# Feature-major input and output through direct DMA, with the layer-0 modulation slabs deferred into the attention loop

A Trainium2 kernel in raw Bass for eight cores, reviewed for correctness before it was run.

## The reference

~~~python
import jax, jax.numpy as jnp
from jax import lax
import numpy as np
D_MODEL = 1024
BATCH = 16
SEQ = 256
DEPTH = 2
DEC_BATCH = 4
DEC_SEQ = 2048
PAST_LEN = 512
GRID_W = 64
N_HEADS = 8
N_KV_HEADS = 2
HEAD_DIM = 64
GQA_GROUP = N_HEADS // N_KV_HEADS
ATTN_WIDTH = N_HEADS * HEAD_DIM
KV_WIDTH = N_KV_HEADS * HEAD_DIM
WINDOW = 128
BLOCK = 128
ROPE_BASE = 10000.0
CONV_WIDTH = 512
CHUNK = 128
GMLP_WIDTH = 1024
GMLP_GROUPS = 8
GMLP_GROUP_DIM = GMLP_WIDTH // GMLP_GROUPS
D_FF = 2816
EPS = 1e-6
NEG_INF = -1e30
N_EVEN = (DEPTH + 1) // 2
N_ODD = DEPTH // 2
N_ATTN_LAYERS = N_EVEN
EVEN_IN_WIDTH = ATTN_WIDTH + 2 * KV_WIDTH + 3 * CONV_WIDTH
kernel_name = 'hybrid_prefix_diffusion_step'
def rms_norm(x, g):
    xf = x.astype(jnp.float32)
    y = xf * lax.rsqrt(jnp.mean(xf * xf, axis=-1, keepdims=True) + EPS)
    return (y * g.astype(jnp.float32)).astype(x.dtype)
def dwconv3(x, w):
    xp = jnp.pad(x, ((0, 0), (1, 1), (0, 0)))
    return xp[:, :-2] * w[0] + xp[:, 1:-1] * w[1] + xp[:, 2:] * w[2]
def grid_angles(n_tokens):
    rows = n_tokens // GRID_W
    row = jnp.repeat(jnp.arange(rows), GRID_W).astype(jnp.float32)
    col = jnp.tile(jnp.arange(GRID_W), rows).astype(jnp.float32)
    n_freq = HEAD_DIM // 4
    inv = ROPE_BASE ** (-jnp.arange(n_freq, dtype=jnp.float32) / n_freq)
    return row[:, None] * inv, col[:, None] * inv
def rope_half(x, ang):
    n = ang.shape[-1]
    cos = jnp.cos(ang)[None, :, None, :]
    sin = jnp.sin(ang)[None, :, None, :]
    x1 = x[..., :n].astype(jnp.float32)
    x2 = x[..., n:].astype(jnp.float32)
    return jnp.concatenate([x1 * cos - x2 * sin, x2 * cos + x1 * sin], axis=-1).astype(x.dtype)
def axial_rope(x, row_ang, col_ang):
    half = HEAD_DIM // 2
    return jnp.concatenate([rope_half(x[..., :half], row_ang), rope_half(x[..., half:], col_ang)], axis=-1)
def ctx_self_attention(q, k, v, sink):
    B, S = q.shape[0], q.shape[1]
    nb = S // BLOCK
    qb = jnp.moveaxis(q.reshape(B, nb, BLOCK, N_KV_HEADS, GQA_GROUP, HEAD_DIM), 1, 0)
    sink_b = sink.astype(jnp.float32).reshape(1, N_KV_HEADS, GQA_GROUP, 1, 1)
    scale = HEAD_DIM ** -0.5
    def one_block(qi):
        s = jnp.einsum('bqhgd,bkhd->bhgqk', qi, k).astype(jnp.float32) * scale
        s = jnp.concatenate([jnp.broadcast_to(sink_b, s.shape[:-1] + (1,)), s], axis=-1)
        p = jax.nn.softmax(s, axis=-1)[..., 1:].astype(v.dtype)
        return jnp.einsum('bhgqk,bkhd->bqhgd', p, v)
    o = lax.map(one_block, qb)
    return jnp.moveaxis(o, 0, 1).reshape(B, S, ATTN_WIDTH)
def latent_window_attention(q, k, v, kc, vc, sink):
    B, L = q.shape[0], q.shape[1]
    nb = L // BLOCK
    scale = HEAD_DIM ** -0.5
    qb = q.reshape(B, nb, BLOCK, N_KV_HEADS, GQA_GROUP, HEAD_DIM)
    pad = ((0, 0), (BLOCK, BLOCK), (0, 0), (0, 0))
    idx = jnp.arange(nb)[:, None] * BLOCK + jnp.arange(3 * BLOCK)[None, :]
    kw = jnp.pad(k, pad)[:, idx]
    vw = jnp.pad(v, pad)[:, idx]
    qpos = jnp.arange(nb)[:, None, None] * BLOCK + jnp.arange(BLOCK)[None, :, None]
    kpos = idx[:, None, :] - BLOCK
    valid = (jnp.abs(qpos - kpos) <= WINDOW) & (kpos >= 0) & (kpos < L)
    s_loc = jnp.einsum('bnqhgd,bnkhd->bnhgqk', qb, kw).astype(jnp.float32) * scale
    s_loc = jnp.where(valid[None, :, None, None], s_loc, NEG_INF)
    s_ctx = jnp.einsum('bnqhgd,bkhd->bnhgqk', qb, kc).astype(jnp.float32) * scale
    sink_b = jnp.broadcast_to(sink.astype(jnp.float32).reshape(1, 1, N_KV_HEADS, GQA_GROUP, 1, 1),
                              s_loc.shape[:-1] + (1,))
    p = jax.nn.softmax(jnp.concatenate([sink_b, s_loc, s_ctx], axis=-1), axis=-1)
    p_loc = p[..., 1:1 + 3 * BLOCK].astype(v.dtype)
    p_ctx = p[..., 1 + 3 * BLOCK:].astype(v.dtype)
    o = (jnp.einsum('bnhgqk,bnkhd->bnqhgd', p_loc, vw)
         + jnp.einsum('bnhgqk,bkhd->bnqhgd', p_ctx, vc))
    return o.reshape(B, L, ATTN_WIDTH)
def even_projections(h, w_in, q_g, k_g):
    B, T = h.shape[0], h.shape[1]
    z = h @ w_in
    cuts = np.cumsum([ATTN_WIDTH, KV_WIDTH, KV_WIDTH, CONV_WIDTH, CONV_WIDTH]).tolist()
    q, k, v, b_gate, c_gate, hv = jnp.split(z, cuts, axis=-1)
    q = rms_norm(q.reshape(B, T, N_HEADS, HEAD_DIM), q_g)
    k = rms_norm(k.reshape(B, T, N_KV_HEADS, HEAD_DIM), k_g)
    v = v.reshape(B, T, N_KV_HEADS, HEAD_DIM)
    return q, k, v, b_gate, c_gate, hv
def short_conv(b_gate, c_gate, hv, w):
    return b_gate * dwconv3(c_gate * hv, w)
def gmlp_mixer(h, w_in, v_g, w_s, b_s, w_out):
    B, T = h.shape[0], h.shape[1]
    nc = T // CHUNK
    u, v = jnp.split(jax.nn.gelu(h @ w_in), 2, axis=-1)
    v = rms_norm(v, v_g).reshape(B, nc, CHUNK, GMLP_GROUPS, GMLP_GROUP_DIM)
    s = jnp.einsum('gts,bnsgc->bntgc', w_s, v) + b_s.T[:, :, None]
    return (u * s.reshape(B, T, GMLP_WIDTH)) @ w_out
def conv_ffn(h, w_up, conv_w, w_down):
    z = dwconv3(h @ w_up, conv_w)
    g, val = jnp.split(z, 2, axis=-1)
    return (jax.nn.silu(g) * val) @ w_down
def adaln(cond, w, b):
    m = jax.nn.silu(cond) @ w + b
    return [t[:, None, :] for t in jnp.split(m, 6, axis=-1)]
def modulate(x, g, shift, scale):
    return rms_norm(x, g) * (1 + scale) + shift
def setup_inputs(seed: int = 0) -> dict:
    key = jax.random.key(seed)
    ks = jax.random.split(key, 24)
    def nrm(k, shape, scale):
        return jax.random.normal(k, shape, jnp.float32) * scale
    D = D_MODEL
    return {
        'x_prompt': nrm(ks[0], (BATCH, SEQ, D), 1.0),
        'x_sample': nrm(ks[1], (DEC_BATCH, DEC_SEQ, D), 1.0),
        'cache_k': nrm(ks[2], (DEC_BATCH, N_ATTN_LAYERS, PAST_LEN, N_KV_HEADS, HEAD_DIM), 1.0),
        'cache_v': nrm(ks[3], (DEC_BATCH, N_ATTN_LAYERS, PAST_LEN, N_KV_HEADS, HEAD_DIM), 1.0),
        'c': nrm(ks[4], (DEC_BATCH, D), 1.0),
        'c_ctx': nrm(ks[5], (D,), 1.0),
        'ada_w': nrm(ks[6], (DEPTH, D, 6 * D), 0.5 * D ** -0.5),
        'ada_b': nrm(ks[7], (DEPTH, 6 * D), 0.02),
        'norm_mix_g': 1.0 + nrm(ks[8], (DEPTH, D), 0.05),
        'norm_ffn_g': 1.0 + nrm(ks[9], (DEPTH, D), 0.05),
        'w_in_even': nrm(ks[10], (N_EVEN, D, EVEN_IN_WIDTH), D ** -0.5),
        'q_norm_g': 1.0 + nrm(ks[11], (N_EVEN, HEAD_DIM), 0.05),
        'k_norm_g': 1.0 + nrm(ks[12], (N_EVEN, HEAD_DIM), 0.05),
        'sink_logit': nrm(ks[13], (N_EVEN, N_HEADS), 0.5),
        'short_conv_w': nrm(ks[14], (N_EVEN, 3, CONV_WIDTH), 3 ** -0.5),
        'w_out_even': nrm(ks[15], (N_EVEN, ATTN_WIDTH + CONV_WIDTH, D), (ATTN_WIDTH + CONV_WIDTH) ** -0.5),
        'w_in_odd': nrm(ks[16], (N_ODD, D, 2 * GMLP_WIDTH), D ** -0.5),
        'gmlp_norm_g': 1.0 + nrm(ks[17], (N_ODD, GMLP_WIDTH), 0.05),
        'w_spatial': nrm(ks[18], (N_ODD, GMLP_GROUPS, CHUNK, CHUNK), 0.5 * CHUNK ** -0.5),
        'b_spatial': 1.0 + nrm(ks[19], (N_ODD, GMLP_GROUPS, CHUNK), 0.1),
        'w_out_odd': nrm(ks[20], (N_ODD, GMLP_WIDTH, D), GMLP_WIDTH ** -0.5),
        'w_up': nrm(ks[21], (DEPTH, D, 2 * D_FF), D ** -0.5),
        'ffn_conv_w': nrm(ks[22], (DEPTH, 3, 2 * D_FF), 3 ** -0.5),
        'w_down': nrm(ks[23], (DEPTH, D_FF, D), D_FF ** -0.5),
    }
def reference(x_prompt, x_sample, cache_k, cache_v, c, c_ctx, ada_w, ada_b, norm_mix_g, norm_ffn_g,
              w_in_even, q_norm_g, k_norm_g, sink_logit, short_conv_w, w_out_even,
              w_in_odd, gmlp_norm_g, w_spatial, b_spatial, w_out_odd, w_up, ffn_conv_w, w_down):
    row_ang, col_ang = grid_angles(x_sample.shape[1])
    cond_ctx = c_ctx[None, :]
    xp, xs = x_prompt, x_sample
    new_k, new_v = [], []
    for l in range(DEPTH):
        shp, scp, gtp, shp2, scp2, gtp2 = adaln(cond_ctx, ada_w[l], ada_b[l])
        shs, scs, gts, shs2, scs2, gts2 = adaln(c, ada_w[l], ada_b[l])
        hp = modulate(xp, norm_mix_g[l], shp, scp)
        hs = modulate(xs, norm_mix_g[l], shs, scs)
        if l % 2 == 0:
            e = l // 2
            qp, kp, vp, bp, cp, up = even_projections(hp, w_in_even[e], q_norm_g[e], k_norm_g[e])
            mix_p = jnp.concatenate([ctx_self_attention(qp, kp, vp, sink_logit[e]),
                                     short_conv(bp, cp, up, short_conv_w[e])], axis=-1) @ w_out_even[e]
            new_k.append(kp)
            new_v.append(vp)
            qs, ks_, vs, bs, cs, us = even_projections(hs, w_in_even[e], q_norm_g[e], k_norm_g[e])
            qs = axial_rope(qs, row_ang, col_ang)
            ks_ = axial_rope(ks_, row_ang, col_ang)
            attn_s = latent_window_attention(qs, ks_, vs, cache_k[:, e], cache_v[:, e], sink_logit[e])
            mix_s = jnp.concatenate([attn_s, short_conv(bs, cs, us, short_conv_w[e])], axis=-1) @ w_out_even[e]
        else:
            o = l // 2
            mix_p = gmlp_mixer(hp, w_in_odd[o], gmlp_norm_g[o], w_spatial[o], b_spatial[o], w_out_odd[o])
            mix_s = gmlp_mixer(hs, w_in_odd[o], gmlp_norm_g[o], w_spatial[o], b_spatial[o], w_out_odd[o])
        xp = xp + gtp * mix_p
        xs = xs + gts * mix_s
        xp = xp + gtp2 * conv_ffn(modulate(xp, norm_ffn_g[l], shp2, scp2), w_up[l], ffn_conv_w[l], w_down[l])
        xs = xs + gts2 * conv_ffn(modulate(xs, norm_ffn_g[l], shs2, scs2), w_up[l], ffn_conv_w[l], w_down[l])
    new_cache_k = jnp.stack(new_k, axis=1)
    new_cache_v = jnp.stack(new_v, axis=1)
    return (xp, xs, new_cache_k, new_cache_v)
~~~

## The kernel before

This version passed the check below.

Parts that the change does not touch are left out, as marked.

~~~python
import math
from contextlib import ExitStack
import numpy as np
import concourse.bass as bass
import concourse.mybir as mybir
from concourse.bass_utils import run_bass_kernel_spmd
F32 = mybir.dt.float32
BF16 = mybir.dt.bfloat16
AF = mybir.ActivationFunctionType
ALU = mybir.AluOpType
ENGINES = ("pe", "act", "dve", "pool", "sp")
class Acc:
    __slots__ = ("ap", "name", "box")
    def __init__(self, ap, name, box):
        self.ap = ap
        self.name = name
        self.box = box
class T:
    def __init__(self, handle, name, shape, psum=False):
        self.h = handle
        self.name = name
        self.shape = tuple(shape)
        self.psum = psum
    def __getitem__(self, idx):
# ... lines 25 to 42 left out
        return Acc(self.h[idx], self.name, tuple(box))
    def whole(self):
        return self[tuple(slice(None) for _ in self.shape)]
def reg(acc_like, ap):
    return Acc(ap, acc_like.name, acc_like.box)
def dram(ap):
    return Acc(ap, "dram:", None)
def _overlap(b1, b2):
# ... lines 51 to 71 left out
class Prog:
# ... lines 73 to 91 left out
    def add(self, eng, emit, reads=(), writes=(), is_dma=False):
# ... lines 93 to 124 left out
        return op
    def mm(self, out, lhsT, rhs, start=True, stop=True):
        return self.add("pe", lambda e: e.matmul(out.ap, lhsT.ap, rhs.ap, start=start, stop=stop),
                        reads=[lhsT, rhs], writes=[out])
    def transpose(self, out, in_, ident):
        return self.add("pe", lambda e: e.transpose(out.ap, in_.ap, ident.ap),
                        reads=[in_, ident], writes=[out])
# ... lines 132 to 165 left out
    def stt(self, eng, out, in0, scalar, in1, op0, op1):
# ... lines 167 to 171 left out
        return self.add(eng, lambda e: e.scalar_tensor_tensor(out.ap, in0.ap, sc, in1.ap, op0, op1),
                        reads=reads, writes=[out])
    def copy(self, eng, out, in_):
        if eng == "act":
            return self.add(eng, lambda e: e.copy(out.ap, in_.ap), reads=[in_], writes=[out])
# ... lines 177 to 179 left out
    def memset(self, eng, out, val):
        return self.add(eng, lambda e: e.memset(out.ap, val), writes=[out])
    def dma(self, q, out, in_, final=False):
        op = self.add(q, lambda e: e.dma_start(out.ap, in_.ap), reads=[in_], writes=[out], is_dma=True)
        if final:
# ... lines 185 to 280 left out
D = 1024
KC = 8
NS_IN = 1281
NS_QA = 1280
# ... lines 285 to 288 left out
NPR = 256
EPS = 1e-6
DFF = 2816
NFC = 22
class Seg:
    def __init__(self, name, xc0, hc0, n, cond, vb0):
        self.name = name
        self.xc0 = xc0
# ... lines 297 to 300 left out
SEG_S = Seg("s", 0, 1, NS_IN, 0, 0)
SEG_P0 = Seg("p0", NS_IN, NS_IN + 3, NPR, 1, 11)
SEG_P1 = Seg("p1", NS_IN + NPR, NS_IN + 3 + NPR + 2, NPR, 1, 13)
SEGS = [SEG_S, SEG_P0, SEG_P1]
XC = NS_IN + 2 * NPR
HC = NS_IN + 2 + 2 * (NPR + 2)
NVB = 15
SLOT_G = (0, 2, 1, 3)
def split(n, maxw):
# ... lines 310 to 314 left out
    for i in range(k):
        w = base + (1 if i < rem else 0)
        out.append((t, t + w))
        t += w
    return out
def seg_tiles(ranges, maxw):
    out = []
    for seg, n in ranges:
        for (a, b) in split(n, maxw):
            out.append((seg, a, b))
    return out
def build(stop_after=None):
    nc = bass.Bass("TRN2", target_bir_lowering=False)
    def din(name, shape):
        return nc.dram_tensor(name, list(shape), F32, kind="ExternalInput")
    def dout(name, shape):
        return nc.dram_tensor(name, list(shape), F32, kind="ExternalOutput")
    d_xs = din("xs", [NS_IN, D])
    d_xp = din("xp", [2 * NPR, D])
    d_ck = din("ck", [512, 128])
    d_cv = din("cv", [512, 128])
    d_cond = din("cond", [128, KC, 2])
    d_adaw = din("ada_w", [2, D, 6 * D])
    d_adab = din("ada_bT", [128, 2, 48])
    d_gmix = din("gmixT", [128, 2, KC])
    d_gffn = din("gffnT", [128, 2, KC])
    d_win_e = din("w_in_even", [D, 2304])
    d_wout_e = din("w_out_even", [D, D])
    d_win_o = din("w_in_odd", [D, 2048])
    d_wout_o = din("w_out_odd", [D, D])
    d_wup = din("w_up", [2, D, 2 * DFF])
    d_wdn = din("w_down", [2, DFF, D])
    d_qk = din("qkg", [128, 2])
    d_sink = din("sink4", [4, 2, 64])
    d_sind = din("slotind", [4, 512])
    d_scw = din("scw", [128, 4, 3])
    d_fcw = din("fcw", [128, 2, 2 * NFC, 3])
    d_gvn = din("gvn_b", [128, D])
    d_wst = din("w_sT", [128, 8, 128])
    d_bsp = din("bsp", [128, 8, 128])
    d_cos = din("cos", [128, NS_IN])
    d_sin = din("sin", [128, NS_IN])
    d_cst = din("consts", [128, 4, 128])
    d_msk = din("masks", [128, 2, 512])
    d_ys = dout("ys", [NS_F1, D])
    d_yp = dout("yp", [2 * NPR, D])
    d_nk = dout("nk", [2 * NPR, 128])
    d_nv = dout("nv", [2 * NPR, 128])
    P = Prog(nc)
    es = ExitStack()
    with es:
        def sb(name, shape, dt=F32, stack=es):
            return T(stack.enter_context(nc.sbuf_tensor("sb_" + name, list(shape), dt)), "sb_" + name, shape)
        sems = {}
        for e in ("pe", "act", "dve", "pool"):
            sems[e] = es.enter_context(nc.semaphore("s_" + e))
        for e, n in (("sp", 12), ("pool", 8)):
            sems["dma_" + e] = [es.enter_context(nc.semaphore(f"d_{e}{i}")) for i in range(n)]
# ... lines 373 to 375 left out
        @contextmanager
        def phase():
            st_ = ExitStack()
            try:
# ... lines 380 to 384 left out
        banks = [T(es.enter_context(nc.psum_tensor(f"ps_b{i}", [128, 512], F32)), f"ps_b{i}", [128, 512], psum=True)
                 for i in range(8)]
        bank_rr = [0]
        def bank(lo=0, hi=8):
            i = lo + bank_rr[0] % (hi - lo)
            bank_rr[0] += 1
# ... lines 391 to 411 left out
        tmpa = [sb(f"tmpa{i}", [128, 512]) for i in range(2)]
        ws_state = {"i": 0, "pref": {}}
        def w_issue(key, src_fn, ncols_list):
            buf = wslab[ws_state["i"] % 2]
            ws_state["i"] += 1
            off = 0
            for (c0, c1) in ncols_list:
                w = c1 - c0
                P.dma("pool", buf[:, :, off:off + w], dram(src_fn(c0, c1)))
                off += w
            ws_state["pref"][key] = buf
            return buf
        def w_get(key, src_fn, cols):
            if key in ws_state["pref"]:
                return ws_state["pref"].pop(key)
            b = w_issue(key, src_fn, cols)
            ws_state["pref"].pop(key)
            return b
        def src_2d(dt_, rows_pat="(k p) c -> p k c"):
            apv = dt_.ap().rearrange(rows_pat, p=128)
            return lambda c0, c1: apv[:, :, c0:c1]
        def src_3d(dt_, l):
            apv = dt_.ap()[l].rearrange("(k p) c -> p k c", p=128)
            return lambda c0, c1: apv[:, :, c0:c1]
        P.memset("dve", hT.whole(), 0.0)
        P.memset("dve", epst.whole(), EPS)
        for (t_, d_) in ((ident, d_cst.ap()[:, 0, :]), (cond, d_cond.ap()), (adab, d_adab.ap()), (gmix, d_gmix.ap()),
                         (gffn, d_gffn.ap()), (qkg, d_qk.ap()), (scw, d_scw.ap()), (fcw, d_fcw.ap())):
            P.dma("sp", t_.whole(), dram(d_))
        P.dma("pool", ones_bf.whole(), dram(d_cst.ap()[:, 1, :]))
        P.dma("pool", bones_bf.whole(), dram(d_cst.ap()[:, 2, :]))
        P.dma("pool", rmat_bf.whole(), dram(d_cst.ap()[:, 3, :]))
        P.dma("pool", ident_bf.whole(), dram(d_cst.ap()[:, 0, :]))
        P.ts("dve", qkg[:, 0:1], qkg[:, 0:1], 0.125, None, ALU.mult)
        P.act(scb.whole(), cond.whole(), AF.Silu)
        def ada_slab(l, m, slab, mb=None):
            if mb is None:
                mb = bank()
            for fc in range(KC):
                col = fc * 2
                for k in range(KC):
                    P.mm(mb[:, col:col + 2], slab[:, k, fc * 128:(fc + 1) * 128], scb[:, k, :],
                         start=(k == 0), stop=(k == KC - 1))
            for j in range(2):
                src = reg(mb[:, :], mb.h[:, 0:16].rearrange("p (c j) -> p c j", j=2)[:, :, j])
                P.tt("dve", modv[:, l, m * KC:(m + 1) * KC, j], src, adab[:, l, m * KC:(m + 1) * KC], ALU.add)
        def ada_gmod(l):
            for which, gt in ((0, gmix), (1, gffn)):
                for j in range(2):
                    sc = modv[:, l, (1 + 3 * which) * KC:(2 + 3 * which) * KC, j]
                    P.stt("dve", gmod[:, l, which, :, j], sc, 1.0, gt[:, l, :], ALU.add, ALU.mult)
        rstd_main = rstd
        tmpa_main = tmpa
        def mod_ap(l, m, k, j):
            return modv[:, l, m * KC + k:m * KC + k + 1, j]
        def norm_mod(l, which, ranges, sq, sq2=None, rstd2=None, tmp2=None):
            tl = seg_tiles(ranges, 384)
            piped = sq2 is not None
            def bufs(i):
                if piped and i % 2 == 1:
                    return sq2, rstd2, tmp2
                return sq, rstd_main, tmpa_main
            def stage_a(i):
                seg, t0, t1 = tl[i]
                sq_, rstd_, _ = bufs(i)
                n = t1 - t0
                xc = seg.xc0 + t0
                P.act(sq_[:, :, 0:n], xT[:, :, xc:xc + n], AF.Square)
                b = bank()
                for k in range(KC):
                    P.mm(b[:, 0:n], ones_bf[:, :], sq_[:, k, 0:n], start=(k == 0), stop=(k == KC - 1))
# ... lines 483 to 500 left out
            else:
                stage_a(0)
                for i in range(len(tl)):
                    if i + 1 < len(tl):
                        stage_a(i + 1)
                    stage_b(i)
        def norm_mod_batched(l, which, ranges, sqs, rstd_all, tmps, part="both"):
            tl = seg_tiles(ranges, 384)
            assert len(tl) <= 8
# ... lines 510 to 527 left out
            for i, (seg, t0, t1) in enumerate(tl if part != "stats" else []):
# ... lines 529 to 533 left out
                for k in range(KC):
# ... lines 535 to 539 left out
                    else:
                        P.tt("pool", tm[:, 0:n], xT[:, k, xc:xc + n], rs, ALU.mult)
                        P.ts("dve", hT[:, k, hc:hc + n], tm[:, 0:n], gmod[:, l, which, k:k + 1, j],
                             mod_ap(l, 3 * which, k, j), ALU.mult, ALU.add)
        def out_proj_residual(slab, srcT, ranges, l, gate_m, src_is_h=False):
            tl = seg_tiles(ranges, 512)
            for o in range(KC):
# ... lines 547 to 556 left out
        def ffn(l, ranges_out, wdn_bufs, actT, tmpf):
# ... lines 558 to 569 left out
            for si, st in enumerate(sts):
# ... lines 571 to 590 left out
                for s in range(nslab):
# ... lines 592 to 599 left out
                    for jj in range(j1 - j0):
                        j = j0 + jj
                        for ti, (seg, t0, t1) in enumerate(st):
# ... lines 603 to 622 left out
                            P.stt("dve", tv[:, 0:n], bv[:, 2:n + 2], fcw[:, l, NFC + j, 2:3], tv[:, 0:n], ALU.mult, ALU.add)
                            if pending is not None:
                                stage_b(pending)
                            pending = (tg, tv, sg, n, j, offs[ti])
                stage_b(pending)
                for s in range(4):
                    wb = wdn_bufs[s % 2]
                    if s >= 2:
                        P.dma("pool", wb.whole(), dram(dn_ap[:, :, 256 * s:256 * (s + 1)]))
                    for oo in range(2):
                        o = 2 * s + oo
                        for ti, (seg, t0, t1) in enumerate(st):
                            n = t1 - t0
                            xc = seg.xc0 + t0
                            b = bank()
                            for k in range(NFC):
                                P.mm(b[:, 0:n], wb[:, k, oo * 128:(oo + 1) * 128], actT[:, k, offs[ti]:offs[ti] + n],
                                     start=(k == 0), stop=(k == NFC - 1))
                            P.stt("dve", xT[:, o, xc:xc + n], b[:, 0:n], mod_ap(l, 5, o, seg.cond),
                                  xT[:, o, xc:xc + n], ALU.mult, ALU.add)
        with phase() as ph:
            xst = [sb(f"xst{i}", [128, D], stack=ph) for i in range(2)]
            n0_sq = [sb(f"sqb0{i}", [128, KC, 384], BF16, stack=ph) for i in range(2)]
            n0_rstd = sb("rstdall0m", [128, XC], stack=ph)
            n0_tmp = [sb(f"tmpn0m_{i}", [128, 512], stack=ph) for i in range(2)]
            n0_rng = [(SEG_S, NS_IN), (SEG_P0, NPR), (SEG_P1, NPR)]
            xblocks = []
            for seg, dsrc in ((SEG_S, d_xs), (SEG_P0, d_xp), (SEG_P1, d_xp)):
                roff = NPR if seg is SEG_P1 else 0
                for (t0, t1) in split_blocks(seg.n):
                    xblocks.append((seg, dsrc, roff, t0, t1))
            def load_block(bi):
                seg, dsrc, roff, t0, t1 = xblocks[bi]
                nt = t1 - t0
                st = xst[bi % 2]
                P.dma("sp", st[0:nt, :], dram(dsrc.ap()[roff + t0:roff + t1, :]))
                for half in range(2):
                    b = bank()
                    for kk in range(4):
                        k = half * 4 + kk
                        P.transpose(b[:, kk * 128:kk * 128 + nt], st[0:nt, k * 128:(k + 1) * 128], ident[0:nt, 0:nt])
                    src = reg(b[:, :], b.h[:, :].rearrange("p (a c) -> p a c", a=4)[:, :, 0:nt])
                    dst = xT[:, half * 4:half * 4 + 4, seg.xc0 + t0:seg.xc0 + t1]
                    P.copy("act" if half == 0 else "dve", dst, src)
            w_issue(("ada", 0, 0), src_3d(d_adaw, 0), [(0, D)])
            w_issue(("ada", 0, 1), src_3d(d_adaw, 0), [(D, 2 * D)])
            nb_ = len(xblocks)
            done_ = 0
            for m in range(6):
                upto = min(nb_, (nb_ * (m + 1) + 3) // 4)
                while done_ < upto:
                    load_block(done_)
                    done_ += 1
                slab = w_get(("ada", 0, m), src_3d(d_adaw, 0), [(m * D, (m + 1) * D)])
                ada_slab(0, m, slab)
                if m + 2 < 6:
                    w_issue(("ada", 0, m + 2), src_3d(d_adaw, 0), [((m + 2) * D, (m + 3) * D)])
                elif m == 4:
                    w_issue(("win_e", 0), src_2d(d_win_e), [(0, 768)])
                if m == 3:
                    assert done_ == nb_
                    norm_mod_batched(0, 0, n0_rng, n0_sq, n0_rstd, None, part="stats")
            assert done_ == nb_
            ada_gmod(0)
            norm_mod_batched(0, 0, n0_rng, n0_sq, n0_rstd, tmpa_main + n0_tmp, part="apply")
        def l0_body():
          if stop_after != "load":
            with phase() as ph:
                mixT = sb("mixT", [128, KC, XC], BF16, stack=ph)
                KTd = sb("KTd", [128, 2, XC], BF16, stack=ph)
                Vtok = sb("Vtok", [128, NVB, 2, 128], BF16, stack=ph)
                KcTd = sb("KcTd", [128, 2, 512], BF16, stack=ph)
                Vc = sb("Vc", [128, 4, 2, 128], BF16, stack=ph)
                PT = [sb(f"PT{i}", [128, 512], BF16, stack=ph) for i in range(3)]
                masks = sb("masks", [128, 2, 512], BF16, stack=ph)
                cosT = sb("cosT", [128, NS_IN], BF16, stack=ph)
                sinT = sb("sinT", [128, NS_IN], BF16, stack=ph)
                sink4 = sb("sink4", [4, 2, 64], stack=ph)
                zo4 = sb("zo4", [4, 2, 128], BF16, stack=ph)
                sind = sb("sind", [4, 512], BF16, stack=ph)
                knf = sb("knf", [128, 2 * NPR], stack=ph)
                tq = [sb(f"tq{i}", [128, 512], stack=ph) for i in range(4)]
                qnb = sb("qnb", [128, 512], BF16, stack=ph)
# ... lines 706 to 720 left out
                P.act(zo4[:, :, 64:128], sink4.whole(), AF.Exp)
                P.memset("pool", Vtok.whole(), 1.0)
                P.memset("pool", Vc.whole(), 1.0)
                if True:
                    cst = tq[0]
                    cdup = tq[1]
                    for h_ in range(2):
                        P.dma("pool", Vc[:, :, h_, 0:64],
                              dram(d_cv.ap().rearrange("(b p) c -> p b c", p=128)[:, :, h_ * 64:(h_ + 1) * 64]))
                    P.dma("sp", reg(cst[:, :], cst.h[:, :].rearrange("p (b c) -> p b c", b=4)),
                          dram(d_ck.ap().rearrange("(b p) c -> p b c", p=128)))
                    for cb in range(4):
                        for h in range(2):
                            P.copy("dve", cdup[:, h * 128:h * 128 + 64], cst[:, cb * 128 + h * 64:cb * 128 + (h + 1) * 64])
                            P.copy("act", cdup[:, h * 128 + 64:h * 128 + 128], cst[:, cb * 128 + h * 64:cb * 128 + (h + 1) * 64])
                        b = bank()
                        for h in range(2):
                            P.transpose(b[:, h * 128:(h + 1) * 128], cdup[:, h * 128:(h + 1) * 128], ident[:, :])
                        for h in range(2):
                            P.copy("dve" if h == 0 else "act", KcTd[:, h, cb * 128:(cb + 1) * 128], b[:, h * 128:(h + 1) * 128])
                if stop_after == "l0a":
                    raise _Stop()
                src_e = src_2d(d_win_e)
                slabA = w_get(("win_e", 0), src_e, [(0, 768)])
                w_issue(("win_e", 1), src_e, [(768, 1024), (1280, 1536), (1792, 2048)])
                in_tiles = seg_tiles([(SEG_S, NS_IN), (SEG_P0, NPR), (SEG_P1, NPR)], 510)
                def qk_norm_a(bz, n, si_):
                    sq_ = qnb if si_ == 0 else qnb2
                    P.act(sq_[:, 0:n], bz[:, 0:n], AF.Square)
                    b2 = bank()
                    P.mm(b2[:, 0:n], bones_bf[:, :], sq_[:, 0:n])
                    return b2
                def qk_norm_b(bz, b2, n, gcol, dst_f, si_):
                    rs_ = rstd if si_ == 0 else rstdq
                    P.act(rs_[:, 0:n], b2[:, 0:n], AF.Ln, bias=epst[:, 0:1], scale=1.0 / 64)
                    P.act(rs_[:, 0:n], rs_[:, 0:n], AF.Exp, scale=-0.5)
                    P.stt("dve", dst_f[:, 0:n], bz[:, 0:n], qkg[:, gcol:gcol + 1], rs_[:, 0:n], ALU.mult, ALU.mult)
                def rope(src_f, n, t0, dst):
                    qb_, t2_, t3_ = (qb16, tq[2], tq[3]) if rope_it[0] % 2 == 0 else (qb16b, tq2b, tq3b)
                    rope_it[0] += 1
                    P.copy("act", qb_[:, 0:n], src_f[:, 0:n])
                    b3 = bank()
                    P.mm(b3[:, 0:n], rmat_bf[:, :], qb_[:, 0:n])
                    P.tt("pool", t2_[:, 0:n], src_f[:, 0:n], cosT[:, t0:t0 + n], ALU.mult)
                    P.tt("dve", t3_[:, 0:n], b3[:, 0:n], sinT[:, t0:t0 + n], ALU.mult)
                    P.tt("pool", dst, t2_[:, 0:n], t3_[:, 0:n], ALU.add)
                for (seg, t0, t1) in in_tiles:
                    n = t1 - t0
# ... lines 769 to 807 left out
                for seg in SEGS:
                    for bi, (t0, t1) in enumerate(split_blocks(seg.n)):
# ... lines 810 to 812 left out
                        for k in range(KC):
                            P.mm(bz[0:nt, 0:128], hT[:, k, hc:hc + nt], slabA[:, k, 640:768],
                                 start=(k == 0), stop=(k == KC - 1))
                        P.copy("act", Vtok[0:nt, seg.vb0 + bi, :, 0:64],
                               reg(bz[0:nt, 0:128], bz.h[0:nt, 0:128].rearrange("p (h d) -> p h d", h=2)))
                        if seg is not SEG_S:
                            pb = seg.vb0 - 11 + bi
                            P.copy("dve", tq[3][0:nt, pb * 128:(pb + 1) * 128], bz[0:nt, 0:128])
                P.dma("sp", dram(d_nv.ap().rearrange("(b p) c -> p b c", p=128)),
                      reg(tq[3][:, :], tq[3].h[:, :].rearrange("p (b c) -> p b c", b=4)), final=True)
                if True:
                    kst = tq[2]
                    for pb in range(4):
                        b = bank()
                        P.transpose(b[:, 0:128], knf[:, pb * 128:(pb + 1) * 128], ident[:, :])
                        P.copy("dve", kst[:, pb * 128:(pb + 1) * 128], b[:, 0:128])
                    P.dma("sp", dram(d_nk.ap().rearrange("(b p) c -> p b c", p=128)),
                          reg(kst[:, :], kst.h[:, :].rearrange("p (b c) -> p b c", b=4)), final=True)
                if stop_after == "l0b":
                    raise _Stop()
                for cs in range(2):
                    slab = w_get(("win_e", 1 + cs), src_e, None)
                    if cs == 0:
                        w_issue(("win_e", 2), src_e, [(1024, 1280), (1536, 1792), (2048, 2304)])
                    else:
                        w_issue(("ada", 1, 0), src_3d(d_adaw, 1), [(0, D)])
                    for jj in range(2):
                        j = cs * 2 + jj
                        for (seg, t0, t1) in in_tiles:
                            n = t1 - t0
                            xc = seg.xc0 + t0
                            hc = seg.hc0 + t0 - 1
                            bB = bank()
                            bC = bank()
                            bH = bank()
                            for bi, bb in enumerate((bB, bC, bH)):
                                co = bi * 256 + jj * 128
                                for k in range(KC):
                                    P.mm(bb[:, 0:n + 2], slab[:, k, co:co + 128], hT[:, k, hc:hc + n + 2],
                                         start=(k == 0), stop=(k == KC - 1))
                            P.copy("act", tq[0][:, 0:n + 2], bH[:, 0:n + 2])
                            P.tt("dve", tq[1][:, 0:n + 2], bC[:, 0:n + 2], tq[0][:, 0:n + 2], ALU.mult)
                            P.act(tq[2][:, 0:n], tq[1][:, 1:n + 1], AF.Identity, scale=scw[:, j, 1:2])
# ... lines 856 to 858 left out
                if stop_after == "l0d":
                    raise _Stop()
                units = []
                it = 0
                for seg in SEGS:
# ... lines 864 to 896 left out
                def emit_rest(u):
# ... lines 898 to 903 left out
                    OD = banks[6 + it_ % 2]
# ... lines 905 to 911 left out
                    if ki == u["nk"] - 1:
                        den = tq[it_ % 2]
                        on = tq[2 + it_ % 2]
                        if seg is SEG_S:
                            P.recip(den[64:128, :], OD[64:128, :])
                        else:
                            P.act(on[64:128, :], OD[64:128, :], AF.Ln)
                            P.act(den[64:128, :], on[64:128, :], AF.Exp, scale=-1.0)
                        P.copy("dve", den[0:64, :], den[64:128, :])
                        for slot, g in enumerate(SLOT_G):
                            half = g % 2
                            ch = 2 * h + g // 2
                            if half == 0:
                                P.tt("dve", mixT[0:64, ch, q0:q0 + 128], OD[0:64, slot * 128:(slot + 1) * 128],
                                     den[0:64, slot * 128:(slot + 1) * 128], ALU.mult)
                        P.tt("dve", on[0:64, 256:512], OD[0:64, 256:512], den[0:64, 256:512], ALU.mult)
                        for slot, g in enumerate(SLOT_G):
                            half = g % 2
                            ch = 2 * h + g // 2
                            if half == 1:
                                P.copy("dve", mixT[64:128, ch, q0:q0 + 128], on[0:64, slot * 128:(slot + 1) * 128])
                LOOK = 2
                ada_every = max(1, len(units) // 7)
                ada_m = 0
                for i in range(len(units) + LOOK):
                    if i < len(units):
                        emit_S(units[i])
                    if i - LOOK >= 0:
                        emit_rest(units[i - LOOK])
                    if i > 0 and i % ada_every == 0 and ada_m < 6:
                        slab = w_get(("ada", 1, ada_m), src_3d(d_adaw, 1), [(ada_m * D, (ada_m + 1) * D)])
                        if ada_m < 5:
                            w_issue(("ada", 1, ada_m + 1), src_3d(d_adaw, 1), [((ada_m + 1) * D, (ada_m + 2) * D)])
                        else:
                            w_issue(("wout_e", 0), src_2d(d_wout_e), [(0, D)])
                        ada_slab(1, ada_m, slab, mb=banks[2 * ((i + 1) % 3)])
                        ada_m += 1
                assert ada_m == 6
                ada_gmod(1)
                if stop_after == "l0e":
                    raise _Stop()
                slab = w_get(("wout_e", 0), None, None)
                w_issue(("wup", 0, 0, 0), src_3d(d_wup, 0), [(0, 512), (DFF, DFF + 512)])
                ktd_flat = KTd.h[:, :, :].rearrange("p a c -> p (a c)")[:, 0:KC * 384].rearrange("p (k c) -> p k c", k=KC)
                vtk_flat = Vtok.h[:, :, :, :].rearrange("p a b c -> p (a b c)")[:, 0:KC * 384].rearrange("p (k c) -> p k c", k=KC)
                sq_views = [(KTd.whole(), ktd_flat), (Vtok.whole(), vtk_flat)]
                rs_bufs = [tq[0], tq[1], tq0b, tq2b, tq3b, rstdq]
                tm_bufs = tmpa_main + [tq[2], tq[3]]
                otl = seg_tiles([(SEG_S, NS_X1), (SEG_P0, NPR), (SEG_P1, NPR)], 384)
                assert len(otl) <= len(rs_bufs)
                def op_tile(ti_):
                    seg, t0, t1 = otl[ti_]
                    n = t1 - t0
                    xc = seg.xc0 + t0
                    j = seg.cond
                    for o in range(KC):
                        b = bank()
                        for k in range(KC):
                            P.mm(b[:, 0:n], slab[:, k, o * 128:(o + 1) * 128], mixT[:, k, xc:xc + n],
                                 start=(k == 0), stop=(k == KC - 1))
                        P.stt("dve", xT[:, o, xc:xc + n], b[:, 0:n], mod_ap(0, 2, o, j),
# ... lines 973 to 1021 left out
        EARLY = ("load", "l0a", "l0b", "l0d", "l0e", "l0mix")
# ... lines 1023 to 1027 left out
        if stop_after not in EARLY + ("l0",):
# ... lines 1029 to 1034 left out
            with phase() as ph:
# ... lines 1036 to 1075 left out
                def g_stage_b(seg, cb, cp):
                    xc = seg.xc0 + cb * 128
                    vn = vn_s[cp]
                    for gh in range(2):
# ... lines 1080 to 1083 left out
                        tt_ = tg[2 * cp + gh]
                        bview = reg(bsp[:, gh * 4:gh * 4 + 4, :], bsp.h[:, gh * 4:gh * 4 + 4, :].rearrange("p a c -> p (a c)"))
                        P.tt("dve", tt_[:, :], b[:, :], bview, ALU.add)
                        tview = reg(tt_[:, :], tt_.h[:, :].rearrange("p (a c) -> p a c", a=4))
                        uv = uT[:, gh * 4:gh * 4 + 4, xc:xc + 128]
                        P.tt("pool", uv, uv, tview, ALU.mult)
                w_issue(("wout_o", 0), src_2d(d_wout_o), [(0, D)])
                chunks = [(seg, cb) for seg, ntok in rng1 for cb in range(ntok // 128)]
                for i, (seg, cb) in enumerate(chunks):
                    g_stage_a(seg, cb, i % 2)
                    if i > 0:
                        g_stage_b(chunks[i - 1][0], chunks[i - 1][1], (i - 1) % 2)
                g_stage_b(chunks[-1][0], chunks[-1][1], (len(chunks) - 1) % 2)
                slabO = w_get(("wout_o", 0), src_2d(d_wout_o), [(0, D)])
                w_issue(("wup", 1, 0, 0), src_3d(d_wup, 1), [(0, 512), (DFF, DFF + 512)])
                out_proj_residual(slabO, uT, rng1, 1, 2)
        if stop_after not in EARLY + ("l0", "l1mix"):
            ffn_phase(1, [(SEG_S, NS_F1 + 1), (SEG_P0, NPR), (SEG_P1, NPR)],
                      [(SEG_S, NS_F1), (SEG_P0, NPR), (SEG_P1, NPR)], None)
        with phase() as ph:
            yst = [sb(f"yst{i}", [128, D], stack=ph) for i in range(2)]
            blk = 0
            for seg, ddst, nout in ((SEG_S, d_ys, NS_F1), (SEG_P0, d_yp, NPR), (SEG_P1, d_yp, NPR)):
                roff = NPR if seg is SEG_P1 else 0
                for tb in range(nout // 128):
                    t0 = tb * 128
                    st = yst[blk % 2]
                    blk += 1
                    for half in range(2):
                        b = bank()
                        for kk in range(4):
                            k = half * 4 + kk
                            P.transpose(b[:, kk * 128:(kk + 1) * 128], xT[:, k, seg.xc0 + t0:seg.xc0 + t0 + 128], ident[:, :])
                        P.copy("act" if half == 0 else "dve", st[:, half * 512:(half + 1) * 512], b[:, :])
                    P.dma("sp", dram(ddst.ap()[roff + t0:roff + t0 + 128, :]), st.whole(), final=True)
        P.lower(sems)
        run_prog(nc, P)
    return nc, P
def split_blocks(n):
    out = []
    t = 0
    while t < n:
        out.append((t, min(t + 128, n)))
        t += 128
    return out
_CACHE = {}
def _consts():
    ident = np.eye(128, dtype=np.float32)
    ones = np.ones((128, 128), np.float32)
    bones = np.zeros((128, 128), np.float32)
# ... lines 1134 to 1147 left out
    masks = np.stack([np.tile(m_prev, (1, 4)), np.tile(m_next, (1, 4))], axis=1)
    return np.ascontiguousarray(cst), np.ascontiguousarray(masks)
def _rope_tables(pos):
    n_freq = 16
    inv = 10000.0 ** (-np.arange(n_freq, dtype=np.float64) / n_freq)
# ... lines 1153 to 1162 left out
def kernel(x_prompt, x_sample, cache_k, cache_v, c, c_ctx, ada_w, ada_b, norm_mix_g, norm_ffn_g,
# ... lines 1164 to 1175 left out
    shared = {
# ... lines 1177 to 1183 left out
        "qkg": np.ascontiguousarray(np.stack([np.tile(f(q_norm_g)[0], 2), np.tile(f(k_norm_g)[0], 2)], axis=1)),
# ... lines 1185 to 1194 left out
    def variant(mirror):
        tap = [2, 1, 0] if mirror else [0, 1, 2]
        scw = np.ascontiguousarray(scw_n[tap].reshape(3, 4, 128).transpose(2, 1, 0))
        fcw = np.ascontiguousarray(fcw_n[:, tap].reshape(2, 3, 44, 128).transpose(3, 0, 2, 1))
        w = wsp[:, ::-1, ::-1] if mirror else wsp
        w_sT = np.ascontiguousarray(w.transpose(2, 0, 1))
        b = bspn[:, ::-1] if mirror else bspn
        bsp = np.ascontiguousarray(np.broadcast_to(b[None], (128, 8, 128)))
        return {"scw": scw, "fcw": fcw, "w_sT": w_sT, "bsp": bsp}
    var = [variant(False), variant(True)]
    in_maps = []
    for core in range(8):
        b = core // 2
        mirror = core % 2 == 1
        if not mirror:
            pos = np.arange(0, NS_IN)
        else:
            pos = 2047 - np.arange(0, NS_IN)
        xs = np.ascontiguousarray(x_sample[b][pos])
        cos, sin = _rope_tables(pos)
        cond = np.ascontiguousarray(np.stack([c[b].reshape(8, 128).T, c_ctx.reshape(8, 128).T], axis=2))
        m = dict(shared)
        m.update(var[1 if mirror else 0])
        m.update({
            "xs": xs,
            "xp": np.ascontiguousarray((x_prompt[2 * core:2 * core + 2][:, ::-1] if mirror
                                        else x_prompt[2 * core:2 * core + 2]).reshape(2 * NPR, D)),
            "ck": np.ascontiguousarray(cache_k[b, 0].reshape(512, 128)),
            "cv": np.ascontiguousarray(cache_v[b, 0].reshape(512, 128)),
            "cond": cond, "cos": cos, "sin": sin,
        })
        in_maps.append(m)
    res = run_bass_kernel_spmd(nc, in_maps, core_ids=list(range(8)))
    yp = np.zeros((16, NPR, D), np.float32)
    ys = np.zeros((4, 2048, D), np.float32)
    nk = np.zeros((16, 1, NPR, 2, 64), np.float32)
    nv = np.zeros((16, 1, NPR, 2, 64), np.float32)
    for core in range(8):
        r = res.results[core]
        b = core // 2
        sl = slice(None, None, -1) if core % 2 == 1 else slice(None)
        yp[2 * core:2 * core + 2] = r["yp"].reshape(2, NPR, D)[:, sl]
        nk[2 * core:2 * core + 2, 0] = r["nk"].reshape(2, NPR, 2, 64)[:, sl]
        nv[2 * core:2 * core + 2, 0] = r["nv"].reshape(2, NPR, 2, 64)[:, sl]
        if core % 2 == 0:
            ys[b, 0:1024] = r["ys"]
        else:
            ys[b, 1024:2048] = r["ys"][::-1]
    return (yp, ys, nk, nv)
~~~

## The change

The host now passes `xs` and `xp` already transposed as `[128, KC, tokens]`, so the kernel loads `xT` with six DMAs instead of staging tiles and PE transposes. The last FFN stores each finished `xT` tile straight to `ys`/`yp`, and the host transposes back. Only the shift and scale slabs of layer 0 are computed up front. The other four join layer 1's six inside the attention loop, so the projection weights can start loading earlier. The full clear of `hT` shrinks to its padding columns.

~~~diff
--- before.py
+++ after.py
@@ -328,10 +328,10 @@
     def din(name, shape):
         return nc.dram_tensor(name, list(shape), F32, kind="ExternalInput")
     def dout(name, shape):
         return nc.dram_tensor(name, list(shape), F32, kind="ExternalOutput")
-    d_xs = din("xs", [NS_IN, D])
-    d_xp = din("xp", [2 * NPR, D])
+    d_xs = din("xs", [128, KC, NS_IN])
+    d_xp = din("xp", [128, KC, 2 * NPR])
     d_ck = din("ck", [512, 128])
     d_cv = din("cv", [512, 128])
     d_cond = din("cond", [128, KC, 2])
     d_adaw = din("ada_w", [2, D, 6 * D])
@@ -355,10 +355,10 @@
     d_cos = din("cos", [128, NS_IN])
     d_sin = din("sin", [128, NS_IN])
     d_cst = din("consts", [128, 4, 128])
     d_msk = din("masks", [128, 2, 512])
-    d_ys = dout("ys", [NS_F1, D])
-    d_yp = dout("yp", [2 * NPR, D])
+    d_ys = dout("ys", [128, KC, NS_F1])
+    d_yp = dout("yp", [128, KC, 2 * NPR])
     d_nk = dout("nk", [2 * NPR, 128])
     d_nv = dout("nv", [2 * NPR, 128])
     P = Prog(nc)
     es = ExitStack()
@@ -432,9 +432,11 @@
             return lambda c0, c1: apv[:, :, c0:c1]
         def src_3d(dt_, l):
             apv = dt_.ap()[l].rearrange("(k p) c -> p k c", p=128)
             return lambda c0, c1: apv[:, :, c0:c1]
-        P.memset("dve", hT.whole(), 0.0)
+        for seg in SEGS:
+            for cz in (seg.hc0 - 1, seg.hc0 + seg.n):
+                P.memset("dve", hT[:, :, cz:cz + 1], 0.0)
         P.memset("dve", epst.whole(), EPS)
         for (t_, d_) in ((ident, d_cst.ap()[:, 0, :]), (cond, d_cond.ap()), (adab, d_adab.ap()), (gmix, d_gmix.ap()),
                          (gffn, d_gffn.ap()), (qkg, d_qk.ap()), (scw, d_scw.ap()), (fcw, d_fcw.ap())):
             P.dma("sp", t_.whole(), dram(d_))
@@ -454,10 +456,11 @@
                          start=(k == 0), stop=(k == KC - 1))
             for j in range(2):
                 src = reg(mb[:, :], mb.h[:, 0:16].rearrange("p (c j) -> p c j", j=2)[:, :, j])
                 P.tt("dve", modv[:, l, m * KC:(m + 1) * KC, j], src, adab[:, l, m * KC:(m + 1) * KC], ALU.add)
-        def ada_gmod(l):
-            for which, gt in ((0, gmix), (1, gffn)):
+        def ada_gmod(l, whiches=(0, 1)):
+            for which in whiches:
+                gt = gmix if which == 0 else gffn
                 for j in range(2):
                     sc = modv[:, l, (1 + 3 * which) * KC:(2 + 3 * which) * KC, j]
                     P.stt("dve", gmod[:, l, which, :, j], sc, 1.0, gt[:, l, :], ALU.add, ALU.mult)
         rstd_main = rstd
@@ -639,52 +642,30 @@
                                 P.mm(b[:, 0:n], wb[:, k, oo * 128:(oo + 1) * 128], actT[:, k, offs[ti]:offs[ti] + n],
                                      start=(k == 0), stop=(k == NFC - 1))
                             P.stt("dve", xT[:, o, xc:xc + n], b[:, 0:n], mod_ap(l, 5, o, seg.cond),
                                   xT[:, o, xc:xc + n], ALU.mult, ALU.add)
+                            if l == 1:
+                                dst = d_ys if seg is SEG_S else d_yp
+                                r0 = t0 + (NPR if seg is SEG_P1 else 0)
+                                P.dma("sp", dram(dst.ap()[:, o, r0:r0 + n]), xT[:, o, xc:xc + n], final=True)
         with phase() as ph:
-            xst = [sb(f"xst{i}", [128, D], stack=ph) for i in range(2)]
             n0_sq = [sb(f"sqb0{i}", [128, KC, 384], BF16, stack=ph) for i in range(2)]
             n0_rstd = sb("rstdall0m", [128, XC], stack=ph)
             n0_tmp = [sb(f"tmpn0m_{i}", [128, 512], stack=ph) for i in range(2)]
             n0_rng = [(SEG_S, NS_IN), (SEG_P0, NPR), (SEG_P1, NPR)]
-            xblocks = []
-            for seg, dsrc in ((SEG_S, d_xs), (SEG_P0, d_xp), (SEG_P1, d_xp)):
+            slab_sc = w_issue(("ada", 0, 1), src_3d(d_adaw, 0), [(D, 2 * D)])
+            slab_sh = w_issue(("ada", 0, 0), src_3d(d_adaw, 0), [(0, D)])
+            ws_state["pref"].clear()
+            for (seg, t0, t1) in seg_tiles(n0_rng, 384):
                 roff = NPR if seg is SEG_P1 else 0
-                for (t0, t1) in split_blocks(seg.n):
-                    xblocks.append((seg, dsrc, roff, t0, t1))
-            def load_block(bi):
-                seg, dsrc, roff, t0, t1 = xblocks[bi]
-                nt = t1 - t0
-                st = xst[bi % 2]
-                P.dma("sp", st[0:nt, :], dram(dsrc.ap()[roff + t0:roff + t1, :]))
-                for half in range(2):
-                    b = bank()
-                    for kk in range(4):
-                        k = half * 4 + kk
-                        P.transpose(b[:, kk * 128:kk * 128 + nt], st[0:nt, k * 128:(k + 1) * 128], ident[0:nt, 0:nt])
-                    src = reg(b[:, :], b.h[:, :].rearrange("p (a c) -> p a c", a=4)[:, :, 0:nt])
-                    dst = xT[:, half * 4:half * 4 + 4, seg.xc0 + t0:seg.xc0 + t1]
-                    P.copy("act" if half == 0 else "dve", dst, src)
-            w_issue(("ada", 0, 0), src_3d(d_adaw, 0), [(0, D)])
-            w_issue(("ada", 0, 1), src_3d(d_adaw, 0), [(D, 2 * D)])
-            nb_ = len(xblocks)
-            done_ = 0
-            for m in range(6):
-                upto = min(nb_, (nb_ * (m + 1) + 3) // 4)
-                while done_ < upto:
-                    load_block(done_)
-                    done_ += 1
-                slab = w_get(("ada", 0, m), src_3d(d_adaw, 0), [(m * D, (m + 1) * D)])
-                ada_slab(0, m, slab)
-                if m + 2 < 6:
-                    w_issue(("ada", 0, m + 2), src_3d(d_adaw, 0), [((m + 2) * D, (m + 3) * D)])
-                elif m == 4:
-                    w_issue(("win_e", 0), src_2d(d_win_e), [(0, 768)])
-                if m == 3:
-                    assert done_ == nb_
-                    norm_mod_batched(0, 0, n0_rng, n0_sq, n0_rstd, None, part="stats")
-            assert done_ == nb_
-            ada_gmod(0)
+                dsrc = d_xs if seg is SEG_S else d_xp
+                P.dma("sp", xT[:, :, seg.xc0 + t0:seg.xc0 + t1], dram(dsrc.ap()[:, :, roff + t0:roff + t1]))
+            norm_mod_batched(0, 0, n0_rng, n0_sq, n0_rstd, None, part="stats")
+            ada_slab(0, 1, slab_sc, mb=banks[6])
+            w_issue(("win_e", 0), src_2d(d_win_e), [(0, 768)])
+            ada_slab(0, 0, slab_sh, mb=banks[7])
+            w_issue(("win_e", 1), src_2d(d_win_e), [(768, 1024), (1280, 1536), (1792, 2048)])
+            ada_gmod(0, (0,))
             norm_mod_batched(0, 0, n0_rng, n0_sq, n0_rstd, tmpa_main + n0_tmp, part="apply")
         def l0_body():
           if stop_after != "load":
             with phase() as ph:
@@ -741,9 +722,8 @@
                 if stop_after == "l0a":
                     raise _Stop()
                 src_e = src_2d(d_win_e)
                 slabA = w_get(("win_e", 0), src_e, [(0, 768)])
-                w_issue(("win_e", 1), src_e, [(768, 1024), (1280, 1536), (1792, 2048)])
                 in_tiles = seg_tiles([(SEG_S, NS_IN), (SEG_P0, NPR), (SEG_P1, NPR)], 510)
                 def qk_norm_a(bz, n, si_):
                     sq_ = qnb if si_ == 0 else qnb2
                     P.act(sq_[:, 0:n], bz[:, 0:n], AF.Square)
@@ -834,9 +814,9 @@
                     slab = w_get(("win_e", 1 + cs), src_e, None)
                     if cs == 0:
                         w_issue(("win_e", 2), src_e, [(1024, 1280), (1536, 1792), (2048, 2304)])
                     else:
-                        w_issue(("ada", 1, 0), src_3d(d_adaw, 1), [(0, D)])
+                        w_issue(("ada", 0, 2), src_3d(d_adaw, 0), [(2 * D, 3 * D)])
                     for jj in range(2):
                         j = cs * 2 + jj
                         for (seg, t0, t1) in in_tiles:
                             n = t1 - t0
@@ -930,24 +910,28 @@
                             ch = 2 * h + g // 2
                             if half == 1:
                                 P.copy("dve", mixT[64:128, ch, q0:q0 + 128], on[0:64, slot * 128:(slot + 1) * 128])
                 LOOK = 2
-                ada_every = max(1, len(units) // 7)
-                ada_m = 0
+                ada_list = [(0, m) for m in range(2, 6)] + [(1, m) for m in range(6)]
+                ada_every = max(1, len(units) // (len(ada_list) + 1))
+                ada_i = 0
                 for i in range(len(units) + LOOK):
                     if i < len(units):
                         emit_S(units[i])
                     if i - LOOK >= 0:
                         emit_rest(units[i - LOOK])
-                    if i > 0 and i % ada_every == 0 and ada_m < 6:
-                        slab = w_get(("ada", 1, ada_m), src_3d(d_adaw, 1), [(ada_m * D, (ada_m + 1) * D)])
-                        if ada_m < 5:
-                            w_issue(("ada", 1, ada_m + 1), src_3d(d_adaw, 1), [((ada_m + 1) * D, (ada_m + 2) * D)])
+                    if i > 0 and i % ada_every == 0 and ada_i < len(ada_list):
+                        l_, m_ = ada_list[ada_i]
+                        slab = w_get(("ada", l_, m_), None, None)
+                        if ada_i + 1 < len(ada_list):
+                            ln_, mn_ = ada_list[ada_i + 1]
+                            w_issue(("ada", ln_, mn_), src_3d(d_adaw, ln_), [(mn_ * D, (mn_ + 1) * D)])
                         else:
                             w_issue(("wout_e", 0), src_2d(d_wout_e), [(0, D)])
-                        ada_slab(1, ada_m, slab, mb=banks[2 * ((i + 1) % 3)])
-                        ada_m += 1
-                assert ada_m == 6
+                        ada_slab(l_, m_, slab, mb=banks[2 * ((i + 1) % 3)])
+                        ada_i += 1
+                assert ada_i == len(ada_list)
+                ada_gmod(0, (1,))
                 ada_gmod(1)
                 if stop_after == "l0e":
                     raise _Stop()
                 slab = w_get(("wout_e", 0), None, None)
@@ -1099,24 +1083,8 @@
                 out_proj_residual(slabO, uT, rng1, 1, 2)
         if stop_after not in EARLY + ("l0", "l1mix"):
             ffn_phase(1, [(SEG_S, NS_F1 + 1), (SEG_P0, NPR), (SEG_P1, NPR)],
                       [(SEG_S, NS_F1), (SEG_P0, NPR), (SEG_P1, NPR)], None)
-        with phase() as ph:
-            yst = [sb(f"yst{i}", [128, D], stack=ph) for i in range(2)]
-            blk = 0
-            for seg, ddst, nout in ((SEG_S, d_ys, NS_F1), (SEG_P0, d_yp, NPR), (SEG_P1, d_yp, NPR)):
-                roff = NPR if seg is SEG_P1 else 0
-                for tb in range(nout // 128):
-                    t0 = tb * 128
-                    st = yst[blk % 2]
-                    blk += 1
-                    for half in range(2):
-                        b = bank()
-                        for kk in range(4):
-                            k = half * 4 + kk
-                            P.transpose(b[:, kk * 128:(kk + 1) * 128], xT[:, k, seg.xc0 + t0:seg.xc0 + t0 + 128], ident[:, :])
-                        P.copy("act" if half == 0 else "dve", st[:, half * 512:(half + 1) * 512], b[:, :])
-                    P.dma("sp", dram(ddst.ap()[roff + t0:roff + t0 + 128, :]), st.whole(), final=True)
         P.lower(sems)
         run_prog(nc, P)
     return nc, P
 def split_blocks(n):
@@ -1209,17 +1177,18 @@
         if not mirror:
             pos = np.arange(0, NS_IN)
         else:
             pos = 2047 - np.arange(0, NS_IN)
-        xs = np.ascontiguousarray(x_sample[b][pos])
+        xs = np.ascontiguousarray(x_sample[b][pos].T.reshape(KC, 128, NS_IN).transpose(1, 0, 2))
         cos, sin = _rope_tables(pos)
         cond = np.ascontiguousarray(np.stack([c[b].reshape(8, 128).T, c_ctx.reshape(8, 128).T], axis=2))
         m = dict(shared)
         m.update(var[1 if mirror else 0])
         m.update({
             "xs": xs,
             "xp": np.ascontiguousarray((x_prompt[2 * core:2 * core + 2][:, ::-1] if mirror
-                                        else x_prompt[2 * core:2 * core + 2]).reshape(2 * NPR, D)),
+                                        else x_prompt[2 * core:2 * core + 2]).reshape(2 * NPR, D).T
+                                       .reshape(KC, 128, 2 * NPR).transpose(1, 0, 2)),
             "ck": np.ascontiguousarray(cache_k[b, 0].reshape(512, 128)),
             "cv": np.ascontiguousarray(cache_v[b, 0].reshape(512, 128)),
             "cond": cond, "cos": cos, "sin": sin,
         })
@@ -1232,12 +1201,14 @@
     for core in range(8):
         r = res.results[core]
         b = core // 2
         sl = slice(None, None, -1) if core % 2 == 1 else slice(None)
-        yp[2 * core:2 * core + 2] = r["yp"].reshape(2, NPR, D)[:, sl]
+        ypt = r["yp"].transpose(2, 1, 0).reshape(2, NPR, D)
+        yst = r["ys"].transpose(2, 1, 0).reshape(NS_F1, D)
+        yp[2 * core:2 * core + 2] = ypt[:, sl]
         nk[2 * core:2 * core + 2, 0] = r["nk"].reshape(2, NPR, 2, 64)[:, sl]
         nv[2 * core:2 * core + 2, 0] = r["nv"].reshape(2, NPR, 2, 64)[:, sl]
         if core % 2 == 0:
-            ys[b, 0:1024] = r["ys"]
+            ys[b, 0:1024] = yst
         else:
-            ys[b, 1024:2048] = r["ys"][::-1]
+            ys[b, 1024:2048] = yst[::-1]
     return (yp, ys, nk, nv)
~~~

## The check

The check is the build for the chip, then a run in the instruction-level simulator with its race detector on. The run must end, and the outputs must be finite and agree with the reference within bounds. The ways it can end:

A. it passes
B. a data race: two accesses to the same memory (SBUF, PSUM or DRAM) that nothing orders, a PSUM bank conflict among them
C. a semaphore race: a wait that different increments can meet, or an increment or clear that is not ordered with a wait and can change what the wait sees
D. deadlock or hang: instructions wait on each other for ever, whether the build finds the cycle, the simulator stops, or the run times out
E. NaN or inf turns up in an output or on the way
F. wrong values: finite, but they differ from the reference by more than the check allows
G. a read of memory that was never written or still holds another tile's data, or an access out of bounds
H. the build refuses the kernel: no space, an operand or instruction that the hardware rules do not allow, or a check of the builder such as low-precision accumulation
I. the chip stops the program with an error

## The review, before the run

**Layouts.** `x_sample[b][pos].T.reshape(KC, 128, NS_IN).transpose(1, 0, 2)` puts feature k*128+p at `[p, k, t]`. That is what the old transposes of `st[0:nt, k * 128:(k + 1) * 128]` put into `xT[:, k]`. The prompt path does the same after the mirror flip, and `roff = NPR` selects the second prompt. On return, `transpose(2, 1, 0)` gives `[t, k, p]`, which reshapes to D. Safe.

**xT coverage.** `seg_tiles(n0_rng, 384)` yields widths 321, 320, 320, 320, 256, 256. Together they fill all 1793 columns. The stats pass uses the same tiling, so each Square depends on one load. Source and destination are fp32, so the SP queue needs no cast.

**hT uninitialised reads.** The pad columns are 0 and 1282 (S), 1283 and 1540 (P0), 1541 and 1798 (P1). HC is 1799. Layer-0 apply writes every other column. The convolution reads from `hc0 + t0 - 1` for `n + 2` columns, so it ends exactly on a pad. Later FFN ranges are shorter and touch columns already written. DVE issues the memsets before the `gmod` work that apply needs, so a neighbouring write from another engine is ordered after them.

**Weight slabs.** The two buffers alternate as follows:
- ada(0,1) uses 0 and ada(0,0) uses 1.
- win_e0 uses 0, win_e1 uses 1, win_e2 uses 0.
- ada(0,2) uses 1, ada(0,3) uses 0, and so on to ada(1,5) on 0 and wout_e on 1.

Each issue follows, in program order, the last matmul on the buffer it replaces. `pref.clear()` runs before win_e is issued, so no needed key is lost. Every `w_get(..., None, None)` has a matching earlier issue, including ada(0,2) in the `cs == 1` branch.

**Modulation order.** `ada_gmod(0, (0,))` needs m=1 and apply needs m=0; both are ready. The gate m=2 is first used in `op_tile`, and `gmod` for `which=1` is formed after the loop. Both come after all ten slabs.

**Loop count.** Sample units are about 138 and prompt units 16, so about 154. `ada_every` is 154 // 11 = 14, and the ten slabs fall at i = 14 to 140, inside the loop. In general 10*floor(U/11) is below U+2, so the assert holds.

**PSUM banks.** Inside the loop, `banks[2 * ((i + 1) % 3)]` is the same rule as before. The old trigger points (multiples of 22) already hit all three residues. OD stays in banks 6 and 7. In the first phase, ada uses banks 6 and 7 explicitly, and `Prog` still records every access. The `bank()` counter now starts later code from a different value. Where plain `bank()` is used, only the spacing modulo 8 matters.

**DMA semaphores.** This place deserves the least trust, because `add` and `lower` are hidden. SP now issues 8 constants plus 6 loads with no data wait between them, over 12 semaphores, so loads 12 and 13 reuse those of `ident` and `cond`. The final stores reuse them many times as well.

The old version already did this. Load 5 (DMA 13) shared the `cond` semaphore and waited only on PE transposes, which do not follow the read of `cond`. On Pool, DMA 8 (ada 0,4) shared the semaphore of `ones_bf` before its first reader. That version passed with the race detector on, so a guard per semaphore must exist. The Trainium skill's page "DMA: Bandwidth & Descriptors" explains why sharing without one would be unsafe.

**Output stores.** Each store reads the `xT` slice that the `stt` just wrote, which is a tracked dependency. Nothing writes that slice again, and the DRAM slices are disjoint. All carry `final=True`.

**Deadlock.** Pool's win_e0 load waits for PE's ada(0,1). PE waits on Square (ACT), the SP loads and earlier Pool DMAs. All of these precede it, so there is no cycle.

**Space and numerics.** SBUF use falls, and the arithmetic is unchanged apart from order.

A 87%, B 2%, C 3%, D 1%, E 1%, F 3%, G 2%, H 1%, I 0%.

Forecast: A

## The result

The version passed the check. It also gave the right result on a Trainium2 chip.

## Which parts matter

Each of these was run through the same check:

- the change without its part at lines 332 to 360 (from `d_xs = din("xs", [NS_IN, D])`) of the kernel before: was refused by the build ("IndexError: too many indices for AP: access pattern is 2-dimensional, but 3 were indexed /   line 1139, in kernel: _CACHE[key] = build(_stop_after) /   line 661, in build: P.dma("sp", xT[:, :, seg.xc0 + t0:seg.xc0 + t1], dram(dsrc.ap()[:, :, roff + t0:roff + t1]))")

## Why

The version passed, so the check found no fault in the orderings below. What can be traced is why the new arrangement keeps them.

**Layout.** The host sends `x_sample[b][pos].T.reshape(KC, 128, NS_IN).transpose(1, 0, 2)`, so feature k*128+p of token t sits at `[p, k, t]`. That is where the removed transposes put it in `xT`. The way back, `r["ys"].transpose(2, 1, 0).reshape(NS_F1, D)`, is the inverse. Swapping k and p in the output `transpose`, as `transpose(2, 0, 1)`, would permute the features and give finite wrong values (not run).

The one partial run shows only that kernel-side declaration and loader belong together. With the old declarations the build refused `dsrc.ap()[:, :, roff + t0:roff + t1]` with "too many indices for AP". It decides nothing about schedule or ordering.

**Padding of `hT`.** The clear shrank to `for cz in (seg.hc0 - 1, seg.hc0 + seg.n)`. With the printed constants these are columns 0 and 1282, 1283 and 1540, 1541 and 1798, out of 1799. The other 1793 are token columns, and `norm_mod_batched(..., part="apply")` fills them. The convolution reads `hT[:, k, hc:hc + n + 2]` with `hc = seg.hc0 + t0 - 1`, so its outermost reads land on these pads. Missing one pad would feed a never-written column to the matmul, which the simulator holds as NaN (not run).

**Weight buffers.** `w_issue` alternates two slabs:
- ada(0,1) takes 0, ada(0,0) takes 1.
- win_e 0 takes 0, win_e 1 takes 1, win_e 2 takes 0.
- ada(0,2) takes 1, and the ten slabs of `ada_list` alternate until ada(1,5) takes 0.
- `wout_e` takes 1.

Each issue stands, in program order, after the last matmul on the slab it replaces; how `Prog` turns that into a wait is in lines left out. The change also removes the old win_e 1 issue in `l0_body`. Had it stayed, the second issue would have taken buffer 0, still holding `slabA` before its projections, and these would have used the wrong weights (not run).

**Modulation order.** Only slabs 1 and 0 exist when the first apply runs, and `ada_gmod(0, (0,))` reads only slab 1, the scale; apply reads slab 0, the shift. The full `ada_gmod(0)` there would read slab 4 in `modv` before its `ada_slab` (not run). `ada_gmod(0, (1,))` comes after the loop, where `assert ada_i == len(ada_list)` has checked that all ten slabs were emitted. The gates, slabs 2 and 5, are first used in the output projection and the FFN, both later.

**Output stores.** Each store reads the slice that the `P.stt` just above it wrote, through the access lists that `P.dma` hands to `add`. The layer-1 FFN writes a given `o` and tile once, nothing shown after it writes `xT`, and the DRAM slices are disjoint.

**DMA semaphores.** Eight constant loads and six `xT` loads now go out on SP against 12 semaphores. How `Prog` hands them out and guards reuse is in lines left out. The pass with the race detector on shows that the check found no race in the reuse in this version, not by what mechanism it is guarded. It also does not show whether the explicit `banks[6]` and `banks[7]` are needed.

## On a chip

The Trainium skill's page "DMA: Bandwidth & Descriptors" says two DMAs in flight on one semaphore can satisfy a wait before the first has fully landed. Here the version also gave the right result on a Trainium2 chip. That supports the reuse of the 12 SP semaphores, but nothing shown says how many runs were made.

## The review in hindsight

The forecast of A was right. The deciding step was the slab ledger, "ada(0,1) uses 0 and ada(0,0) uses 1", carried through to `wout_e`. The moved win_e 1 issue and the reordered ada slabs were the likeliest place for an overwrite. The count of the six pad columns closed the other serious risk.

Two steps were weaker than they read. "so a guard per semaphore must exist" argues from the old version's pass and assumes a round-robin handout that lies in lines left out; it is a good inference, not a proof.

The ordering given for the `hT` memsets, that DVE issues them before the `gmod` work, is beside the point. The pad columns are disjoint from what apply writes, and what matters is that the PE reads of the pads follow the memsets.

The count of about 154 units was an estimate, but the general bound given with it covers the assert for any count of 11 units or more.

## What to carry to other kernels

When a change moves prefetches through a rotating pair of buffers, write out which buffer every issue takes from the first to the last, and check that the last reader of the replaced contents precedes it in program order and that a semaphore wait, written or generated, holds the load until that reader is done. When a full clear is narrowed, count the columns still cleared and the columns written before the first read against the buffer width and the widest read. When a tensor's layout changes at the kernel boundary, change the declaration, the loader and the host transposes together; here the loader without the new declaration was refused by the build.
